# A change to a kernel

A Trainium2 kernel in raw Bass. Each change is traced through the code before it is run; then its result is given, and at the end why.

## The inputs

From the reference program:

~~~python
D_MODEL = 1024
BATCH = 1
SEQ = 256
DEPTH = 1
HEAD_DIM = 64
SWA_HEADS = 8
SWA_KV_HEADS = 2
SWA_WINDOW = 128
SWA_BLOCK = 128
RNN_WIDTH = D_MODEL
RNN_BLOCKS = 16
RNN_BLOCK_WIDTH = RNN_WIDTH // RNN_BLOCKS
RNN_CONV = 4
RGLRU_C = 8.0
MOBA_HEADS = 8
MOBA_BLOCK = 256
MOBA_TOPK = 3
NUM_BUCKETS = 32
MAX_DISTANCE = 2048
D_FF = 2816
FFN_CONV = 3
RMS_EPS = 1e-6
NEG_INF = -1e30
N_BRANCH = 3
SWA_Q = SWA_HEADS * HEAD_DIM
SWA_KV = SWA_KV_HEADS * HEAD_DIM
MOBA_W = MOBA_HEADS * HEAD_DIM
IN_WIDTHS = (SWA_Q, SWA_KV, SWA_KV, RNN_WIDTH, RNN_WIDTH, MOBA_W, MOBA_W, MOBA_W, N_BRANCH * D_MODEL)
IN_OFFSETS = tuple(sum(IN_WIDTHS[:i + 1]) for i in range(len(IN_WIDTHS) - 1))
D_IN = sum(IN_WIDTHS)
D_MIX = SWA_Q + RNN_WIDTH + MOBA_W
DEPTH_2 = 2
MEM_LEN = 256
CONV_D = D_MODEL
CONV_K = 31
N_HEADS = 8
V_DIM = 2 * HEAD_DIM
QK_D = N_HEADS * 2 * HEAD_DIM
ATTN_D = N_HEADS * V_DIM
Q_BLOCK = 128
N_BUCKETS = 32
MAX_DISTANCE_2 = 128
POOL_WINDOWS = (2, 4, 8, 16)
X_HEADS = 4
def setup_inputs(seed=0):
    out = dict(first_inputs(seed))
    for name, value in second_inputs(seed + 1).items():
        if name != "x":
            out[name + "_2"] = value
    return out
def setup_inputs(seed=0):
    import zlib
    import numpy as np
    out = dict(_drawn_inputs(seed))
    spreads = {}
    factors = {'norm_mix': 5.022,
     'norm_ffn': 2.702,
     'qnorm_a': 8.0,
     'knorm_a': 8.0,
     'sinks': 8.0,
     'rnn_conv_b': 7.56,
     'rnn_gate_a_b': 8.0,
     'rnn_gate_x_b': 8.0,
     'qnorm_c': 8.0,
     'knorm_c': 8.0,
     'ffn_conv_b': 6.599,
     'conv_dw_b_2': 2.894,
     'conv_ln_b_2': 6.385,
     'attn_lam_2': 5.036}
    for name, (base, spread) in spreads.items():
        noise = np.random.default_rng([zlib.crc32(name.encode()), seed]).standard_normal(out[name].shape)
        drawn = base * np.exp(spread * noise) if base else spread * noise
        out[name] = __import__('jax').numpy.asarray(drawn.astype(out[name].dtype))
    for name, factor in factors.items():
        out[name] = (out[name] * factor).astype(out[name].dtype)
    return out
~~~

## The kernel

This version passes the check below. Parts that the changes do not touch are left out, as marked.

~~~python
import math
from contextlib import ExitStack
import concourse.bass as bass
from concourse import mybir
F32 = mybir.dt.float32
F32R = mybir.dt.float32r
ALU = mybir.AluOpType
ACT = mybir.ActivationFunctionType
AX_X = mybir.AxisListType.X
P = 128
T = 256
TT = T // P
D = 1024
NF = D // P
DFF = 2816
HD = 64
LINE = 384
# ... lines 18 to 20 left out
CONV_K = 31
RNN_K = 4
FFN_K = 3
LAYERS = 2
UNIT_KT = 4
COLS = 256
RAW = 6
# ... lines 28 to 32 left out
W_IN_1 = dict(qa=(0, 512), ka=(512, 128), va=(640, 128), xr=(768, 1024), yr=(1792, 1024), qc=(2816, 512),
              kc=(3328, 512), vc=(3840, 512), g=(4352, 3072))
# ... lines 35 to 40 left out
        at = 0
# ... lines 42 to 60 left out
def plan(stop=None):
    S = []
# ... lines 63 to 71 left out
    def add(kind, **k):
        S.append((kind, k))
    def gemm(w, col, kts, x, evac, ft0=0, form="F", cols=COLS, side=(), src=None, **k):
# ... lines 75 to 78 left out
        for j in range(n):
            nk = min(per, kts - j * per)
            u = dict(k, n=len(units), w=w, col=col, kt0=j * per, nkt=nk, x=x, ft0=ft0, form=form, cols=cols,
                     pair=p["id"], first=j == 0, last=j == n - 1, src=src)
# ... lines 83 to 100 left out
        for kind, k in S:
# ... lines 102 to 104 left out
        for kind, k in S:
# ... lines 106 to 108 left out
        for kind, k in S:
# ... lines 110 to 117 left out
    def split(buf, gen, src, fts=NF, ft0=0, **k):
# ... lines 119 to 187 left out
        if cfg in ("swa", "moba"):
# ... lines 189 to 206 left out
    def done(tag):
        return stop == tag
    def residual(key, form, **k):
        xv[0] += 1
        pending.append(dict(key=key, form=form, v=xv[0], **k))
# ... lines 212 to 230 left out
    for n in range(3, NF):
        first, second, sums = mod_vector(n, initial, 2 * n)
# ... lines 233 to 237 left out
    add("turn_x")
# ... lines 239 to 241 left out
    add("log_exp")
    add("x_rstd")
# ... lines 244 to 249 stand in the diff
    add("adapt", key="b1h", rstd="b1x", shift=0, scale=1, norm="norm_mix", after=None, v=0)
    def z1(name, j, evac, form="F", cols=COLS, **k):
        gemm("w_in", W_IN_1[name][0] + j * COLS, NF, ("H", "b1h"), evac, form=form, cols=cols, **k)
    waiting, normed = [], []
    def qk_units(name, n, dst, gain):
# ... lines 255 to 314 left out
    def mod_slots(chunks):
        slots, behind = [], []
        for n in chunks:
            s = new_stat()
            first, second, sums = mod_vector(n, s, 0)
# ... lines 320 to 322 left out
    add("hankel", which=0, l=0, after=None)
    xy, swa_in, moba_in = collect(inputs_xy), collect(inputs_swa), collect(inputs_moba)
    moba_in = spread(moba_in, attention("swa", 4))
    moba_in.append(("hankel", dict(which=1, l=0, after=("scores", "swa", 3))))
    xr_units = 1 + max(i for i, (kind, _) in enumerate(xy) if kind == "evac_xr")
# ... lines 328 to 333 stand in the diff
    first = len(moba) * 3 // 7
    rest = xy[xr_units:] + swa_in + moba_in + spread(oa, moba[:first])
    rest = spread(rest, rnn_slots())
    rest += spread(collect(merge_b), moba[first:])
    def merge_c():
        split("G", "oc", "qc", fts=4, ft0=4)
# ... lines 340 to 381 left out
                add("gain", key=key, l=l, row=(1, 7)[i], tile="f2", after=("unit", units[-1]["n"]))
# ... lines 383 to 390 left out
    def mixer(l):
# ... lines 392 to 405 left out
        def queries_pool():
            after = readers.get("G")
# ... lines 408 to 441 left out
        add("gain", key=key, l=l, row=3, tile="m", after=("turned", f"diff{l}", 7, 0))
# ... lines 443 to 451 left out
        for c in range(4):
            start = len(S)
            gemm("w_out_2", c * COLS, NF, ("H", key + "o"), "evac_ytok", form="T", c=c, yk=key, l=l)
            if c in (1, 2):
                first = next(i for i in range(start, len(S)) if S[i][0] == "unit")
# ... lines 457 to 476 left out
        add("gain", key=key, l=l, row=5, tile="c", after=("unit", readers["M"]))
# ... lines 478 to 507 left out
def build(nc, a, out, scratch, marks, final, stop=None):
    steps, splits, raws, stat_before = plan(stop)
    ctx = ExitStack()
    sb = lambda name, shape, dt=F32: ctx.enter_context(nc.sbuf_tensor(name, shape, dt))
    RAWB = sb("raw_weights", [P, RAW, UNIT_KT, COLS])
# ... lines 513 to 516 left out
    RX, RY, RQ = sb("rstd_x", [P, T]), sb("rstd_y", [P, T]), sb("rstd_q", [P, 2, T])
    RT = sb("rstd_tok", [P, TT])
    ASQ = sb("small_squares", [P, 2, 2, T])
    CT = sb("param_cols", [P, NCOLS])
    HALFB = sb("half_gate_bias", [P, 2 * NF])
# ... lines 522 to 528 stand in the diff
    RYT = sb("rstd_y_tok", [P, TT])
    NM, DEN, RD, ES = sb("neg_max", [P, 4]), sb("den", [P, 4]), sb("rden", [P, 4]), sb("sink_exp", [P, 4])
    HH, HL = sb("h_hi", [P, NF, T], F32R), sb("h_lo", [P, NF, T], F32R)
    def overlay(**shapes):
        with ExitStack() as c:
            return {n: c.enter_context(nc.sbuf_tensor(n, *(s if isinstance(s, tuple) else (s,)), F32)
                                       if not isinstance(s, tuple) else nc.sbuf_tensor(n, s[0], s[1]))
# ... lines 536 to 545 stand in the diff
                   fe1=[P, 2, T], hf1=[P, 2, 2, T])
# ... lines 547 to 559 stand in the diff
    ROWS = ASQ[:, 0].rearrange("p a t -> p (a t)")[:, 0:T].rearrange("p (b q) -> p b q", b=TT)
    GAIN = {"f2": o_f2["gain_f"][:], "m": o_m["k"][:, 0:4, :].rearrange("p f t -> p (f t)"), "c": o_c["gain_c"][:]}
    RT8 = sb("adapt_gain", [P, NF])
    MGS = {"b1": SQ[:], "m": o_m["pu"][:]}
    last_x = max(k["v"] for kind, k in steps if kind == "update_x")
    GP = ctx.enter_context(nc.psum_tensor("gemm_ps", [P, 2, 2, 512], F32))
    PB = ctx.enter_context(nc.psum_tensor("misc_ps", [P, 4, 512], F32))
    GPF = GP[:].rearrange("p a b c -> p (a b c)")
    PBF = PB[:].rearrange("p a b -> p (a b)")
    STAT = PB[:, 3, :]
# ... lines 570 to 576 stand in the diff
        "pe_setup", "pool_setup"]
    sems = {n: ctx.enter_context(nc.semaphore(n)) for n in names}
    count = {}
    def up(name, reached=None, by=1):
        count[name] = count.get(name, 0) + by
        if reached is not None:
            marks[reached] = (name, count[name])
        return count[name]
    def mark(reached, name):
        marks[reached] = (name, count[name])
    def at(*reached):
        assert reached in marks or not final, reached
        return marks.get(reached, (None, 1))[1]
    def done(reached):
        assert reached in marks or not final, reached
        name, value = marks.get(reached, (names[0], 1))
        return sems[name], value
# ... lines 594 to 600 left out
    BUF = {"x": X, "y": Y, "qa": o_b1["qa"], "ka": o_b1["ka"], "qc": o_b1["qc"], "kc": o_b1["kc"], "va": o_b1["va"],
# ... lines 602 to 610 left out
    def unit_of(buf, i, u):
        if u["cols"] <= COLS:
# ... lines 613 to 618 stand in the diff
            kt = i // 2 if cfg == "swa" else i
            vcol = (lambda m: (i // 2) * HD) if cfg == "swa" else (lambda m: (2 * i + m) * HD)
# ... lines 621 to 634 stand in the diff
                    v=[[v[:, b, (2 * i + f) * P:(2 * i + f + 1) * P] for b in (0, 1)] for f in (0, 1)],
                    hank=None, E=o_c["e3"], PT=o_c["pt3"], o=q[:, 2 * i:2 * i + 2, :], causal=False, pack="cross",
                    hname=None)
    def scores_at(c, qt, m, nk):
        return PB[:, qt, 0:nk] if c["maps"] == 1 else PB[:, m, P * qt:P * qt + nk]
# ... lines 640 to 645 left out
    def ready_of(k):
        src, f, gen = k["src"], k["f"], k["gen"]
# ... lines 648 to 666 left out
    def _(sp):
# ... lines 668 to 670 left out
        src = {"norm_mix": a["norm_mix"], "norm_ffn": a["norm_ffn"], "b_mod": a["b_mod"],
               "rnn_conv_w": a["rnn_conv_w"], "rnn_conv_b": a["rnn_conv_b"], "gate_a_b": a["rnn_gate_a_b"],
               "gate_x_b": a["rnn_gate_x_b"], "lambda": a["rnn_lambda"], "ffn_conv_w": a["ffn_conv_w"],
               "ffn_conv_b": a["ffn_conv_b"]}
# ... lines 675 to 679 left out
        def load_rows(tiles, sem, mark):
            for i in tiles:
                for name, at_, n in ROW_TILES[i][1]:
# ... lines 683 to 689 left out
                    first = used.get(name, 0)
                    used[name] = first + n
                    flat = bass.AP(tensor=ap.tensor, offset=ap.offset + first * P, ap=[[P, n], [1, P]])
                    sp.dma_start(o_set["rows"][at_:at_ + n, i, :], flat).then_inc(sems[sem], 16)
                    up(sem, mark, by=16)
        for u in raws:
            r = u["raw"]
            if r == RAW:
                sp.dma_start(IDENT[:], a["ident"]).then_inc(sems["ident_in"], 16)
                up("ident_in", ("ident",), by=16)
# ... lines 700 to 707 stand in the diff
                load_rows(range(1, len(ROW_TILES)), "rows_in2", ("rows2",))
            if r >= RAW:
                sp.wait_ge(*done(("free", r - RAW)))
            w = W_DRAM[u["w"]](u).rearrange("(k p) n -> p k n", p=P)
            if u["src"] == "mod":
                sp.dma_start(mod_raw(r), w[:, :, u["col"]:u["col"] + P]).then_inc(sems[f"raw_landed{r % RAW}"], 16)
# ... lines 714 to 716 left out
            dst = RAWB[:, r % RAW, 0:u["nkt"], :] if u["src"] == "dup" else unit_of(RAWB, r % RAW, u)
            sem = f"raw_landed{r % RAW}"
# ... lines 719 to 729 left out
            sp.dma_start(out[0].rearrange("(t p) d -> p t d", p=P)[:, :, s], XT[:, :, s]).then_inc(sems["y_out"], 16)
            up("y_out", by=16)
        sp.wait_ge(sems["y_out"], count["y_out"])
    @block.tensor
    def _(pe):
# ... lines 735 to 742 left out
                pe.wait_ge(sems["vec_split"], at("split", "H", k["key"], f - 4))
# ... lines 744 to 775 left out
        def pe_unit(u):
# ... lines 777 to 783 left out
                    pe.wait_ge(sems["vec_setup"], at("x", 0, 3))
            ps = GP[:, u["pair"] % 2, :, :]
# ... lines 786 to 816 left out
        def pe_window(k):
            ps, u, g = STAT.rearrange("p (a t) -> p a t", a=2), BUF["pt"], k["g"]
            stat_free(k["s"])
            pe.wait_ge(*done(("tm", "pt", k["l"], g * COLS)))
            pe.wait_ge(sems["windows_in"], at("win", k["l"]))
# ... lines 822 to 827 left out
        def pe_params(k):
            if k["part"] == 0:
                pe.wait_ge(sems["ident_in"], at("ident"))
# ... lines 831 to 837 stand in the diff
            t.then_inc(sems["pe_setup"], 1)
            up("pe_setup", ("rows_T", k["part"]))
        def pe_turn_x(k):
            pe.wait_ge(sems["x_in"], at("xtok"))
# ... lines 842 to 851 left out
            pe.wait_ge(sems["vec_setup"], at("cc"))
# ... lines 853 to 861 left out
            pe.wait_ge(sems["vec_mod"], at("mod_partial", k["turn"]))
# ... lines 863 to 869 left out
            pe.wait_ge(sems["bias_in"], at("bias_in"))
            pe.wait_ge(sems["vec_setup"], at("relb"))
            pe.wait_ge(sems["act_norm"], at("rstd", "b1x"))
            pe.wait_ge(sems["act_setup"], at("cols", 0))
# ... lines 874 to 881 left out
            pe.wait_ge(sems["vec_setup"], at("ones"))
# ... lines 883 to 888 left out
            pe.wait_ge(sems["vec_setup"], at("ones"))
# ... lines 890 to 902 left out
        def pe_qk_norm(k):
            stat_free(k["s"])
            pe.wait_ge(sems["act_drain"], at("asq", k["dst"], k["ft"]))
            pe.wait_ge(sems["consts_in"], at("consts"))
            mm = pe.matmul(STAT[:, :], HEADS[:], ASQ[:, k["b"]].rearrange("p a t -> p (a t)"), start=True, stop=True)
            mm.then_inc(sems["pe_norm"], 1)
            up("pe_norm", ("stat", k["s"]))
        def pe_scores(k):
            c = att(k["cfg"], k["i"])
# ... lines 912 to 921 stand in the diff
            elif k["cfg"][:4] == "diff":
                pe.wait_ge(sems["vec_drain"], at("fm", "q", int(k["cfg"][-1]), k["i"] // 2 * 2))
# ... lines 924 to 926 left out
            for qt in range(2):
                nk = P * (qt + 1) if c["causal"] else T
                for m in range(c["maps"]):
                    ps = scores_at(c, qt, m, nk)
                    if c["pack"] == "cross":
                        for f in (0, 1):
# ... lines 933 to 940 stand in the diff
            c, m = att(k["cfg"], k["i"]), k["m"]
            pe.wait_ge(sems["vec_attn"], at("probs", k["cfg"], k["i"]))
# ... lines 943 to 952 left out
            mm.then_inc(sems["pe_attn"], 1)
            up("pe_attn", ("turned", k["cfg"], k["i"], m))
        def pe_pv(k):
# ... lines 956 to 961 left out
            PT = c["PT"]
# ... lines 963 to 972 left out
            mm.then_inc(sems["pe_attn"], 1)
# ... lines 974 to 980 left out
            mm.then_inc(sems["pe_attn"], 1)
# ... lines 982 to 985 left out
            pe.wait_ge(sems["blocks_in"], at("blocks"))
            pe.wait_ge(sems["pool_setup"], at("bd_zero"))
# ... lines 988 to 1007 left out
            pe.wait_ge(sems["mem_in"], at("memt", k["l"]))
# ... lines 1009 to 1022 left out
        parts = dict(unit=pe_unit, warm=pe_warm, window=pe_window, params=pe_params, turn_x=pe_turn_x, mod=pe_mod, mod_col=pe_mod_col, bias=pe_bias, stat=pe_stat, x_stat=pe_x_stat, turn_h=pe_turn_h, x_tok=pe_x_tok, x_row=pe_x_row,
# ... lines 1024 to 1026 left out
        for kind, k in steps:
# ... lines 1028 to 1030 left out
    def _(act):
# ... lines 1032 to 1046 left out
        def act_setup(k):
            act.wait_ge(sems["c_in"], at("c_in"))
            act.activation(o_set["sgc"][:], o_set["c_cols"][:], ACT.Tanh, scale=0.5).then_inc(sems["act_setup"], 1)
            act.wait_ge(sems["act_setup"], up("act_setup", ("c_tanh",)))
        def act_params(k):
# ... lines 1052 to 1054 left out
                act.copy(CT[:, at_:at_ + n], PBF[:, i * P:i * P + n]).then_inc(sems["act_setup"], 1)
                act.wait_ge(sems["act_setup"], up("act_setup", ("cols", k["part"])))
            if k["part"] == 0:
                act.activation(o_set["spt"][:, 0, :], col("lambda", 0, 8), ACT.Abs).then_inc(sems["act_setup"], 1)
                act.wait_ge(sems["act_setup"], up("act_setup"))
                act.activation(o_set["spt"][:, 0, :], o_set["spt"][:, 0, :], ACT.Exp, scale=-1.0).then_inc(sems["act_setup"], 1)
                act.wait_ge(sems["act_setup"], up("act_setup", ("sp_exp",)))
                act.mul(HALFB[:, 0:8], col("gate_a_b", 0, 8), 0.5).then_inc(sems["act_setup"], 1)
                act.wait_ge(sems["act_setup"], up("act_setup"))
                act.mul(HALFB[:, 8:16], col("gate_x_b", 0, 8), 0.5).then_inc(sems["act_setup"], 1)
                act.wait_ge(sems["act_setup"], up("act_setup", ("half_bias",)))
                act.wait_ge(sems["vec_setup"], at("lam_sum"))
                act.activation(o_set["lams"][:], o_set["lams"][:], ACT.Exp).then_inc(sems["act_setup"], 1)
                act.wait_ge(sems["act_setup"], up("act_setup", ("lam_exp",)))
# ... lines 1069 to 1076 stand in the diff
            p = k["p"]
            of_x = k["src"] == "x"
            squares = SQ if of_x else o_c["msq"]
            act.wait_ge(*done(("x", k["v"], p) if of_x else ("memf", k["key"][:2], p // 2)))
# ... lines 1081 to 1089 left out
            act.wait_ge(sems["vec_setup"], at("eps"))
# ... lines 1091 to 1094 left out
        def act_adapt(k):
            for f in range(NF):
                act.wait_ge(sems["vec_norm"], at("adapted", k["key"], f))
                if k["after"] is not None:
                    act.wait_ge(sems["gemm_done"], at("unit", k["after"]))
                act.activation(HH[:, f, :], Y[:, f, :], ACT.Identity, bias=MODC[:, 8 * k["shift"] + f:8 * k["shift"] + f + 1]).then_inc(sems["act_split"], 1)
                up("act_split", ("split_hi", "H", k["key"], f))
        def act_split(k):
            h = xbuf(k["buf"], k["gen"])[0]
            f = k["f"]
# ... lines 1105 to 1110 stand in the diff
            act.activation(h[:, k["ft0"] + f, :], src, ACT.Copy, scale=col(c[0], c[1] + f) if c else scale).then_inc(sems["act_split"], 1)
            up("act_split", ("split_hi", k["buf"], k["gen"], k["ft0"] + f))
        def act_evac_y(k):
            act.wait_ge(sems["gemm_done"], at("unit", k["last_unit"]))
            ft = k["ft"]
            act.copy(Y[:, ft:ft + 2, :], slot(k["id"])).then_inc(sems["act_drain"], 1)
# ... lines 1117 to 1130 left out
        def act_y_rstd(k):
            n, bias = (4.0, EPS[:, 2:3]) if k["half"] else (1.0, EPS[:, 0:1])
# ... lines 1133 to 1172 left out
            act.copy(BUF[k["dst"]][:, :, k["c0"]:k["c0"] + k["cols"]], GP[:, k["id"] % 2, :, 0:k["cols"]]).then_inc(sems["act_drain"], 1)
            up("act_drain", ("evac", k["id"]))
            mark(("tm", k["dst"], 0), "act_drain")
        def act_softmax(k):
            c = att(k["cfg"], k["i"])
            act.wait_ge(sems["vec_attn"], at("max", k["cfg"], k["i"]))
            for qt in range(2):
                nk = P * (qt + 1) if c["causal"] else T
                for m in range(c["maps"]):
                    j = 2 * qt + m
                    act.activation(c["E"][:, qt, m, 0:nk], scores_at(c, qt, m, nk), ACT.Exp, bias=NM[:, j:j + 1], accum_out=DEN[:, j:j + 1]).then_inc(sems["act_attn"], 1)
# ... lines 1184 to 1189 left out
            act.wait_ge(sems["pe_attn"], at("turned", k["cfg"], k["i"], m))
            n = 512 if c["pack"] == "cross" else 384
            act.copy(c["PT"][:, m * n:(m + 1) * n], TURN[:, 0:n]).then_inc(sems["act_attn"], 1)
# ... lines 1193 to 1195 left out
                act.wait_ge(sems["pe_attn"], at("o_ps", k["cfg"], k["i"]))
# ... lines 1197 to 1199 left out
            act.wait_ge(sems["pe_attn"], at("stat", k["s"]))
# ... lines 1201 to 1222 left out
        def act_rnn_gate(k):
            f = k["f"]
            act.wait_ge(sems["pe_rnn"], at("gates", f))
            act.wait_ge(sems["act_setup"], at("half_bias"))
            if f >= 2:
                act.wait_ge(sems["vec_rnn"], at("m2", f - 2))
            for g in range(2):
                act.activation(o_b1["rg"][:, f % 2, g, :], STAT[:, g * T:(g + 1) * T], ACT.Tanh, scale=0.5,
                               bias=HALFB[:, 8 * g + f:8 * g + f + 1]).then_inc(sems["act_rnn"], 1)
# ... lines 1232 to 1269 left out
        def act_up1(k):
# ... lines 1271 to 1277 left out
            act.copy(o_f1["up"][:, v, :, FFN_K - 1:], slot(k["id"])).then_inc(sems["act_drain"], 1)
# ... lines 1279 to 1281 left out
            for i in range(2):
                f = 22 * v + 2 * j + i
                act.activation(o_f1["uc"][:, j % 2, v, i, :], slot(k["id"])[:, i, :], ACT.Identity,
                               scale=col("ffn_conv_w", 44 * (FFN_K - 1) + f),
                               bias=col("ffn_conv_b", f)).then_inc(sems["act_drain"], 1)
# ... lines 1287 to 1298 left out
                act.activation(CV[:, f, :], o_m["zp"][:, f, 0:T], ACT.Identity, scale=col(f"dw{k['l']}", f), bias=col(f"dw_b{k['l']}", f)).then_inc(sems["act_conv"], 1)
# ... lines 1300 to 1331 left out
        parts = dict(setup=act_setup, params=act_params, bias=act_bias, log_exp=act_log_exp, square=act_square, x_rstd=act_x_rstd, rstd=act_rstd, adapt=act_adapt,
                     split=act_split, evac_y=act_evac_y, evac_ytok=act_ytok, y_rstd=act_y_rstd, x_tok=act_x_tok, x_rstd_tok=act_x_rstd_tok, x_row=act_x_row, evac_qk=act_evac_qk, qk_norm=act_qk_norm,
# ... lines 1334 to 1336 left out
                     hid_split=act_hid_split, conv31=act_conv31, cln_mean=act_cln_mean, cln_var=act_cln_var,
                     cln_out=act_cln_out, window=act_window, evac_pool_w=act_evac_pool_w)
        for kind, k in steps:
# ... lines 1340 to 1352 left out
    def _(dve):
# ... lines 1354 to 1365 left out
            dve.wait_ge(sems["act_setup"], at("c_tanh"))
            sg = o_set["sgc"][:]
            dve.scalar_tensor_tensor(out=sg, in0=sg, scalar=1.0, in1=o_set["c_cols"][:], op0=ALU.add, op1=ALU.mult).then_inc(sems["vec_setup"], 1)
            dve.wait_ge(sems["vec_setup"], up("vec_setup"))
            dve.tensor_scalar(CC[:], sg, 0.5, None, ALU.mult).then_inc(sems["vec_setup"], 1)
            dve.wait_ge(sems["vec_setup"], up("vec_setup", ("cc",)))
            dve.memset(ONES[:], 1.0).then_inc(sems["vec_setup"], 1)
            dve.wait_ge(sems["vec_setup"], up("vec_setup", ("ones",)))
            dve.memset(EPS[:, 0:1], RMS_EPS).then_inc(sems["vec_setup"], 1)
            dve.wait_ge(sems["vec_setup"], up("vec_setup"))
            dve.memset(EPS[:, 1:2], LN_EPS).then_inc(sems["vec_setup"], 1)
            dve.wait_ge(sems["vec_setup"], up("vec_setup"))
            dve.memset(EPS[:, 2:3], 4 * RMS_EPS).then_inc(sems["vec_setup"], 1)
            dve.wait_ge(sems["vec_setup"], up("vec_setup", ("eps",)))
            dve.memset(o_set["relb"][32:33, :], 1.0).then_inc(sems["vec_setup"], 1)
            dve.wait_ge(sems["vec_setup"], up("vec_setup", ("relb",)))
            dve.wait_ge(sems["small_in"], at("small"))
            dve.tensor_scalar(SINK[:], o_set["sinks_in"][:], -1.0, None, ALU.mult).then_inc(sems["vec_setup"], 1)
            dve.wait_ge(sems["vec_setup"], up("vec_setup"))
            lam = o_set["lamb"][:].rearrange("p (a two d) -> p a two d", two=2, d=HD)
            dve.tensor_tensor(o_set["lamp"][:], lam[:, :, 0, :], lam[:, :, 1, :], ALU.mult).then_inc(sems["vec_setup"], 1)
            dve.wait_ge(sems["vec_setup"], up("vec_setup"))
            dve.tensor_reduce(o_set["lams"][:], o_set["lamp"][:], AX_X, ALU.add).then_inc(sems["vec_setup"], 1)
            dve.wait_ge(sems["vec_setup"], up("vec_setup", ("lam_sum",)))
        def vec_turn_x(k):
# ... lines 1391 to 1393 left out
                dve.tensor_copy(X[:, 2 * p:2 * p + 2, :].rearrange("p f t -> p (f t)"), GPF[:, 2 * p * T:(2 * p + 2) * T]).then_inc(sems["vec_setup"], 1)
                dve.wait_ge(sems["vec_setup"], up("vec_setup", ("x", 0, p)))
            dve.wait_ge(sems["act_setup"], at("sp_exp"))
            e, y, y2, s, t = (o_set["spt"][:, i, :] for i in range(5))
            dve.tensor_scalar(y, e, 2.0, None, ALU.add).then_inc(sems["vec_setup"], 1)
# ... lines 1399 to 1427 left out
        def vec_params(k):
# ... lines 1429 to 1431 left out
            dve.wait_ge(sems["act_setup"], at("cols", 1))
            g = col("qk_gain", 0, 4)
            for i, by in enumerate((HD ** -0.5, 1.0, HD ** -0.5, 1.0)):
                dve.tensor_scalar(QG[:, i:i + 1], g[:, i:i + 1], by, None, ALU.mult).then_inc(sems["vec_setup"], 1)
                dve.wait_ge(sems["vec_setup"], up("vec_setup"))
# ... lines 1437 to 1442 stand in the diff
            acc, raw = ACC[:, u["turn"] % 2, :], RAWB[:, u["raw"] % RAW]
            dve.wait_ge(*done(("landed", u["raw"])))
            if u["half"] == 0 and u["turn"] >= 2:
                dve.wait_ge(sems["pe_mod"], at("mod_added", u["turn"] - 2))
            for kt in range(UNIT_KT):
                c = CC[:, u["kt0"] + kt:u["kt0"] + kt + 1]
                if kt == 0 and u["half"] == 0:
                    dve.tensor_scalar(acc, raw[:, kt, :], c, None, ALU.mult).then_inc(sems["vec_mod"], 1)
# ... lines 1451 to 1455 left out
        def vec_mod_sum(k):
            s = slice(k["first"], k["first"] + k["count"])
            dve.wait_ge(sems["pe_mod"], at("mod_cols", k["s"]))
            dve.wait_ge(sems["act_setup"], at("cols", 0))
            dve.tensor_tensor(MODC[:, s], STAT[:, 0:k["count"]], col("b_mod", k["first"], k["count"]), ALU.add).then_inc(sems["vec_mod"], 1)
            dve.wait_ge(sems["vec_mod"], up("vec_mod", ("stat_read", k["s"])))
        def vec_adapt(k):
# ... lines 1463 to 1465 left out
            dve.wait_ge(sems["vec_norm"], up("vec_norm"))
# ... lines 1467 to 1474 stand in the diff
                    if g < 0:
# ... lines 1476 to 1478 left out
                    dve.scalar_tensor_tensor(out=HL[:, g, :], in0=Y[:, g, :], scalar=MODC[:, c:c + 1], in1=HH[:, g, :], op0=ALU.add, op1=ALU.subtract).then_inc(sems["vec_norm"], 1)
                    up("vec_norm", ("split", "H", k["key"], g))
        def vec_split(k):
# ... lines 1482 to 1558 left out
        def vec_softmax(k):
# ... lines 1560 to 1562 left out
            for qt in range(2):
                nk = P * (qt + 1) if c["causal"] else T
# ... lines 1565 to 1587 left out
            E = c["E"]
            if c["pack"] == "diff":
# ... lines 1590 to 1593 left out
                for qt in range(2):
                    nk = P * (qt + 1)
                    dve.tensor_scalar(E[:, qt, 1, 0:nk], E[:, qt, 1, 0:nk], RD[:, 2 * qt + 1:2 * qt + 2], None, ALU.mult).then_inc(sems["vec_attn"], 1)
                    second.append(up("vec_attn"))
                for qt in range(2):
                    nk = P * (qt + 1)
# ... lines 1600 to 1602 left out
            else:
                for qt in range(2):
                    nk = P * (qt + 1) if c["causal"] else T
# ... lines 1606 to 1769 left out
        def vec_conv31(k):
            l = k["l"]
            pair = (k["f"], k["f"] + 1)
# ... lines 1773 to 1819 left out
        def vec_mem_turn(k):
            half = k["half"]
            dve.wait_ge(sems["pe_norm"], at("mem_ps", k["l"], half))
# ... lines 1823 to 1829 stand in the diff
                     evac_gate=vec_evac_gate, evac_branch=vec_evac_branch, evac_ffn_gate=vec_ffn_gate,
                     evac_ffn_val=vec_ffn_val, evac_up1=vec_up1, pads2=vec_pads2,
                     evac_glu=vec_glu, window=vec_window, evac_pool_w=vec_pool_w,
                     cln_mean=vec_cln_mean, cln_out=vec_cln_out, mem_turn=vec_mem_turn)
        for kind, k in steps:
# ... lines 1835 to 1847 left out
    def _(pool):
        def pool_setup(k):
            pool.dma_start(o_set["sinks_in"][:], bass.AP(tensor=a["sinks"].tensor, offset=0, ap=[[0, P], [1, 8]])).then_inc(sems["small_in"], 16)
            up("small_in", by=16)
            pool.dma_start(o_set["lamb"][:], bass.AP(tensor=a["attn_lam_2"].tensor, offset=0, ap=[[0, P], [1, LAYERS * 4 * HD]])).then_inc(sems["small_in"], 16)
            up("small_in", ("small",), by=16)
            pool.dma_start(o_set["onehot"][:], a["onehot"]).then_inc(sems["bias_in"], 16)
            up("bias_in", by=16)
            pool.dma_start(o_set["relb"][0:32, 0:16], a["rel_bias"]).then_inc(sems["bias_in"], 16)
# ... lines 1857 to 1878 stand in the diff
            pool.memset(o_b1["bd"][:], 0.0).then_inc(sems["pool_setup"], 1)
            pool.wait_ge(sems["pool_setup"], up("pool_setup", ("bd_zero",)))
            for g, n in enumerate(("rnn_gate_a_w", "rnn_gate_x_w")):
                w = a[n][0].rearrange("(f two) k n -> two k f n", two=2)
                for h in range(2):
                    pool.dma_start(o_b1["bd"][h * HD:(h + 1) * HD, :, g, h * HD:(h + 1) * HD], w[h]).then_inc(sems["blocks_in"], 16)
                    up("blocks_in", ("blocks",), by=16)
        def pool_hid_split(k):
# ... lines 1887 to 1889 left out
            pool.wait_ge(sems["act_ffn"], at("hid_hi", k["gen"], k["j"]))
            pool.tensor_tensor(l_[:, s, :], src, h[:, s, :], ALU.subtract).then_inc(sems["hidden_rest"], 1)
            up("hidden_rest", ("split", "HID", k["gen"], 2 * k["j"]))
            mark(("split", "HID", k["gen"], 2 * k["j"] + 1), "hidden_rest")
        def pool_gain(k):
            pool.wait_ge(*done(k["after"]))
            src = a["norm_g_2"][k["l"], k["row"]]
            pool.dma_start(GAIN[k["tile"]], bass.AP(tensor=src.tensor, offset=src.offset, ap=[[0, P], [1, D]])).then_inc(sems["gain_in"], 16)
            up("gain_in", ("gain", k["key"]), by=16)
        def pool_mem_load(k):
# ... lines 1900 to 1906 stand in the diff
    ctx.close()
OUT_SHAPE = (1, T, D)
def shape_constants():
# ... lines 1910 to 1932 left out
    return {"ident": np.eye(P, dtype=np.float32), "flip": np.ascontiguousarray(np.eye(P, dtype=np.float32)[::-1]),
            "headsum": heads, "onehot": np.ascontiguousarray(onehot), "windows": windows}
def declare(nc, arrays):
# ... lines 1936 to 1942 stand in the diff
    from concourse.bass_utils import run_bass_kernel_spmd
    arrays = {n: np.ascontiguousarray(v) for n, v in inputs.items()} | shape_constants()
# ... lines 1945 to 1950 left out
~~~

## The check

Each version is built for the chip and then run in the instruction-level simulator with its race detector on. The run must end, and the outputs must be finite and agree with the reference within bounds. A version can fail by a data race, a semaphore race, a deadlock, NaN or inf, wrong values, a read of memory that it has not written, or a refusal by the build. The simulator fills memory that was never written with NaN and refuses most reads of bytes that still belong to an earlier tile.

## Change 1, to the kernel above

~~~diff
--- before.py
+++ after.py
@@ -244,6 +244,7 @@
     S += first_mods[8:16]
     add("bias")
     S += first_mods[16:-1]
+    add("bias_rest")
     for m in range(AHEAD):
         add("presplit", m=m)
     S += first_mods[-1:]
@@ -328,6 +329,7 @@
     S += xy[:xr_units]
     def oa_part():
         split("G", "oa", "qa", fts=4)
+        add("hankel_late", after=("split", "G", "oa", 3))
         merge_ab()
     oa = collect(oa_part)
     moba = attention("moba", 4)
@@ -522,7 +524,9 @@
     MODC = sb("mod_cols", [P, 48])
     ACC = sb("mod_partial", [P, 2, COLS])
     CC, SP4, QG = sb("silu_c", [P, NF]), sb("softplus4", [P, NF]), sb("qk_gains", [P, 4])
-    ONES, IDENT, FLIP, HEADS = (sb(n, [P, P]) for n in ("ones", "ident", "flip", "headsum"))
+    ONES, IDENT = (sb(n, [P, P]) for n in ("ones", "ident"))
+    FLIP = sb("flip", [P, P], F32R)
+    HEADS = sb("headsum", [P, P])
     EPS = sb("eps", [P, 4])
     LAM, SINK = sb("neg_lam", [P, LAYERS]), sb("neg_sinks", [P, 8])
     SX, SY, SS = sb("x_sums", [P, TT]), sb("y_sums", [P, TT, 4]), sb("y_sum", [P, TT])
@@ -536,10 +540,10 @@
                     for n, s in shapes.items()}
     R = F32R
     o_set = overlay(rows=[P, len(ROW_TILES), P], xtok=[P, TT, D], onehot=[33, 3, LINE], relb=[33, 24],
-                    lines=[8, 3, LINE], lamb=[P, LAYERS * 4 * HD], lamp=[P, LAYERS * 2, HD], lams=[P, LAYERS * 2],
+                    lines_hi=([8, 3, LINE], R), lines_lo=([8, 3, LINE], R), lamb=[P, LAYERS * 4 * HD], lamp=[P, LAYERS * 2, HD], lams=[P, LAYERS * 2],
                     spt=[P, 6, NF], sgc=[P, NF], sinks_in=[P, 8], c_cols=[P, NF])
     o_b1 = overlay(gh=([P, NF, T], R), gl=([P, NF, T], R), qa=[P, 4, T], ka=[P, 2, T], va=[P, TT, 128],
-                   qc=[P, 4, T], kc=[P, 4, T], vc=[P, TT, 512], hank1=[P, 8, T], e1=[P, 2, 2, 2, T], pt1=[P, 768],
+                   qc=[P, 4, T], kc=[P, 4, T], vc=[P, TT, 512], hank1=([P, 8, T], R), e1=[P, 2, 2, 2, T], pt1=[P, 768],
                    xr=[P, NF, RNN_K - 1 + T], xc=[P, NF, T], s_all=[P, NF, T], rg=[P, 2, 2, T],
                    gt1=[P, 2, 2, T], bd=[P, NF, 2, P])
     o_f1 = overlay(hidh=([P, 22, T], R), hidl=([P, 22, T], R), up=[P, 2, 2, T + FFN_K - 1], uc=[P, 2, 2, 2, T],
@@ -547,13 +551,15 @@
     o_f2 = overlay(hidh2=([P, 22, T], R), hidl2=([P, 22, T], R), fa=[P, 2, 2, T], fe=[P, 2, 2, T], fb=[P, 2, T],
                    hf=[P, 2, 2, T], gain_f=[P, D])
     o_m = overlay(gh2=([P, NF, T], R), gl2=([P, NF, T], R), q=[P, NF, T], k=[P, NF, T], v=[P, TT, D],
-                  hank2=[P, 8, T], e2=[P, 2, 2, T], pt2=[P, 384], zp=[P, NF, CONV_K - 1 + T],
+                  hank2=([P, 8, T], R), e2=[P, 2, 2, T], pt2=[P, 384], zp=[P, NF, CONV_K - 1 + T],
                   pu=[P, NF, T], tmp2=[P, NF, T], gt2=[P, 2, 2, T], bt2=[P, 2, T],
                   win=[P, 4, T + P])
     o_c = overlay(mh=([P, NF, T], R), ml=([P, NF, T], R), xq=[P, NF, T], xk=[P, NF, T], xv=[P, TT, D],
                   e3=[P, 2, 2, T], pt3=[P, 2 * 512], memt=[P, TT, D], memf=[P, NF, T],
                   msq=[P, NF, T], rm=[P, T], gain_c=[P, D])
     o_b1["bt1"] = o_b1["rg"][:, 0]
+    o_b1["hank_late"] = overlay(below_late=[P, 4 * NF, T // 2], hank_late=([P, 4, T], R))["hank_late"]
+    o_m["hank2_rest"] = overlay(below_rest=[P, 18032], hank2_rest=([P, 8, T], R))["hank2_rest"]
     XT = Y[:].rearrange("p f t -> p (f t)").rearrange("p (b d) -> p b d", b=TT)
     YT = X[:].rearrange("p f t -> p (f t)").rearrange("p (b d) -> p b d", b=TT)
     CV = X
@@ -570,7 +576,7 @@
     TURN = PB[:, 2, :]
     PV = PB[:, 2, :]
     names = [f"raw_landed{i}" for i in range(RAW)] + [
-        "consts_in", "ident_in", "x_in", "bias_in", "small_in", "windows_in", "hankel_in", "gain_in", "line_out", "mem_in", "rows_in", "blocks_in", "y_out",
+        "consts_in", "ident_in", "x_in", "bias_in", "small_in", "windows_in", "hankel_in", "gain_in", "line_out", "flip_in", "hankel_late_in", "mem_in", "rows_in", "blocks_in", "y_out",
         "weights_rounded", "weights_rest", "gemm_done", "act_drain", "vec_drain", "act_norm", "vec_norm", "pe_norm",
         "act_attn", "vec_attn", "pe_attn", "act_rnn", "vec_rnn", "pe_rnn", "act_ffn", "vec_ffn", "act_split",
         "vec_split", "act_conv", "vec_conv", "hidden_rest", "vec_mod", "c_in", "rows_in2", "act_gelu", "vec_gelu", "pe_mod", "act_setup", "vec_setup",
@@ -613,6 +619,12 @@
             return buf[:, i, 0:u["nkt"], 0:u["cols"]]
         wide = buf[:, i].rearrange("p k n -> p (k n)").rearrange("p (k n) -> p k n", n=u["cols"])
         return wide[:, 0:u["nkt"], :]
+    def bias_of(cfg, h):
+        if cfg == "swa":
+            return o_b1["hank1"][:, h, :], o_b1["gl"][:, h, :]
+        if cfg == "moba":
+            return o_b1["hank1"][:, h, :], o_b1["gh"][:, 4 + h, :] if h < 4 else o_b1["hank_late"][:, h - 4, :]
+        return o_m["hank2"][:, h, :], o_m["hank2_rest"][:, h, :]
     def att(cfg, i):
         if cfg in ("swa", "moba"):
             q, k, v = (o_b1["qa"], o_b1["ka"], o_b1["va"]) if cfg == "swa" else (o_b1["qc"], o_b1["kc"], o_b1["vc"])
@@ -621,14 +633,14 @@
             return dict(maps=2, q=[q[64 * m:64 * m + 64, i, :] for m in (0, 1)],
                         k=[k[64 * m:64 * m + 64, kt, :] for m in (0, 1)],
                         v=[[v[:, b, vcol(m):vcol(m) + HD] for b in (0, 1)] for m in (0, 1)],
-                        hank=o_b1["hank1"], head=[2 * i, 2 * i + 1], E=o_b1["e1"][:, i % 2], PT=o_b1["pt1"], o=q[:, i, :],
-                        causal=True, pack="pair", hname=("hank", 0 if cfg == "swa" else 1, 0))
+                        hank=[bias_of(cfg, 2 * i), bias_of(cfg, 2 * i + 1)], E=o_b1["e1"][:, i % 2], PT=o_b1["pt1"], o=q[:, i, :],
+                        causal=True, pack="pair", hname=("hank", 0, 0) if cfg == "swa" else ("hank", 1, 0) if i < 2 else ("hank_late",))
         l = int(cfg[-1])
         if cfg[:4] == "diff":
             q, k, v = o_m["q"], o_m["k"], o_m["v"]
             return dict(maps=2, q=[q[64 * m:64 * m + 64, i, :] for m in (0, 1)],
                         k=[k[64 * m:64 * m + 64, i, :] for m in (0, 1)],
-                        v=[[v[:, b, i * P:(i + 1) * P] for b in (0, 1)]], hank=o_m["hank2"], head=[i, i],
+                        v=[[v[:, b, i * P:(i + 1) * P] for b in (0, 1)]], hank=[bias_of(cfg, i)] * 2,
                         E=o_m["e2"], PT=o_m["pt2"], o=q[:, i, :], causal=True, pack="diff", hname=("hank", 2, l))
         q, k, v = o_c["xq"], o_c["xk"], o_c["xv"]
         return dict(maps=1, q=[[q[:, 2 * i + f, :] for f in (0, 1)]], k=[[k[:, 2 * i + f, :] for f in (0, 1)]],
@@ -700,8 +712,6 @@
                 load_rows((0,), "rows_in", ("rows",))
                 sp.dma_start(o_set["xtok"][:], a["x"][0].rearrange("(t p) d -> p t d", p=P)).then_inc(sems["x_in"], 16)
                 up("x_in", ("xtok",), by=16)
-                sp.dma_start(FLIP[:], a["flip"]).then_inc(sems["consts_in"], 16)
-                up("consts_in", by=16)
                 sp.dma_start(HEADS[:], a["headsum"]).then_inc(sems["consts_in"], 16)
                 up("consts_in", ("consts",), by=16)
             if r == 2 * NF + 3:
@@ -831,7 +841,7 @@
                 pe.wait_ge(sems["rows_in"], at("rows"))
             else:
                 pe.wait_ge(sems["rows_in2"], at("rows2"))
-                pe.wait_ge(sems["act_setup"], at("lines_read"))
+                pe.wait_ge(sems["vec_setup"], at("lines_lo"))
             for i in ((0,) if k["part"] == 0 else range(1, len(ROW_TILES))):
                 n = ROW_TILES[i][0]
                 t = pe.transpose(PBF[:, i * P:i * P + n], o_set["rows"][0:n, i, :], IDENT[0:n, 0:n])
@@ -912,10 +922,16 @@
             if state["scores"] is not None:
                 pe.wait_ge(sems["act_attn"], at("exps", *state["scores"]))
             else:
-                pe.wait_ge(sems["act_setup"], at("lines_read"))
+                pe.wait_ge(sems["vec_setup"], at("lines_lo"))
             state["scores"] = (k["cfg"], k["i"])
             if c["hname"] is not None:
-                pe.wait_ge(sems["hankel_in"], at(*c["hname"]))
+                pe.wait_ge(sems["flip_in"], at("flip"))
+                pe.wait_ge(sems["hankel_late_in" if c["hname"] == ("hank_late",) else "hankel_in"], at(*c["hname"]))
+                for m in range(c["maps"]):
+                    for n, part in enumerate(c["hank"][m]):
+                        for qt in range(2):
+                            nk = P * (qt + 1)
+                            pe.matmul(scores_at(c, qt, m, nk), FLIP[:], part[:, T - nk:T], start=n == 0 and qt == 0, stop=False, skip_group_check=True)
             if k["cfg"] in ("swa", "moba"):
                 pe.wait_ge(sems["vec_norm"], at("qk", "qa" if k["cfg"] == "swa" else "qc", k["i"] // 2 * 2))
                 pe.wait_ge(sems["vec_norm"], at("qk", "ka", 0))
@@ -933,8 +949,7 @@
                             mm = pe.matmul(ps, c["q"][0][f][:, qt * P:(qt + 1) * P], c["k"][0][f], start=f == 0,
                                            stop=f == 1)
                     else:
-                        pe.matmul(ps, c["q"][m][:, qt * P:(qt + 1) * P], c["k"][m][:, 0:nk], start=True, stop=False)
-                        mm = pe.matmul(ps, FLIP[:], c["hank"][:, c["head"][m], T - nk:T], start=False, stop=True)
+                        mm = pe.matmul(ps, c["q"][m][:, qt * P:(qt + 1) * P], c["k"][m][:, 0:nk], start=False, stop=True, skip_group_check=True)
             mm.then_inc(sems["pe_attn"], 1)
             up("pe_attn", ("scores", k["cfg"], k["i"]))
         def pe_turn(k):
@@ -1069,8 +1084,8 @@
         def act_bias(k):
             act.wait_ge(sems["pe_setup"], at("lines_ps"))
             for i in range(3):
-                act.copy(o_set["lines"][:, i, :], PB[0:8, i, 0:LINE]).then_inc(sems["act_setup"], 1)
-                act.wait_ge(sems["act_setup"], up("act_setup", ("lines_read",)))
+                act.copy(o_set["lines_hi"][:, i, :], PB[0:8, i, 0:LINE]).then_inc(sems["act_setup"], 1)
+                up("act_setup", ("lines_hi",))
         def act_log_exp(k):
             act.preload_act_table_set("natural_log_exp_and_others")
         def act_square(k):
@@ -1105,6 +1120,8 @@
             act.wait_ge(*done(ready_of(k)))
             if k["after"] is not None:
                 act.wait_ge(sems["gemm_done"], at("unit", k["after"]))
+            if k["gen"] == "ob" and f == 4:
+                act.wait_ge(sems["pe_attn"], at("scores", "moba", 1))
             src = source(k)
             c = k.get("col")
             scale = 0.5 if k.get("half") else 1.0
@@ -1437,6 +1454,11 @@
             for l in range(LAYERS):
                 dve.tensor_scalar(col(f"subln{l}"), col(f"subln{l}"), 1.0 - lam_init(l), None, ALU.mult).then_inc(sems["vec_setup"], 1)
                 dve.wait_ge(sems["vec_setup"], up("vec_setup"))
+        def vec_bias_rest(k):
+            dve.wait_ge(sems["act_setup"], at("lines_hi"))
+            for i in range(3):
+                dve.tensor_tensor(o_set["lines_lo"][:, i, :], PB[0:8, i, 0:LINE], o_set["lines_hi"][:, i, :], ALU.subtract).then_inc(sems["vec_setup"], 1)
+                up("vec_setup", ("lines_lo",))
         def vec_mod(u):
             if u["by"] == "tensor":
                 return
@@ -1467,8 +1489,9 @@
             dve.tensor_tensor(a8, a8, col(k["norm"], 0, 8), ALU.mult).then_inc(sems["vec_norm"], 1)
             dve.wait_ge(sems["vec_norm"], up("vec_norm"))
             dve.wait_ge(sems["act_norm"], at("rstd", k["rstd"]))
-            dve.wait_ge(sems["line_out"], at("lines_out"))
             for f in range(NF):
+                if f == NF - 1:
+                    dve.wait_ge(sems["line_out"], at("lines_out"))
                 dve.scalar_tensor_tensor(out=Y[:, f, :], in0=X[:, f, :], scalar=a8[:, f:f + 1], in1=RX[:], op0=ALU.mult, op1=ALU.mult).then_inc(sems["vec_norm"], 1)
                 up("vec_norm", ("adapted", k["key"], f))
                 for g in ((f - 1,) if f < NF - 1 else (f - 1, f)):
@@ -1823,7 +1846,7 @@
             dve.tensor_copy(o_c["memf"][:, 4 * half:4 * half + 4, :].rearrange("p f t -> p (f t)"),
                             PBF[:, 0:1024]).then_inc(sems["vec_norm"], 1)
             up("vec_norm", ("memf", f"l{k['l']}", half))
-        parts = dict(setup=vec_setup, params=vec_params, turn_x=vec_turn_x, mod=vec_mod, mod_sum=vec_mod_sum, adapt=vec_adapt, split=vec_split,
+        parts = dict(setup=vec_setup, bias_rest=vec_bias_rest, params=vec_params, turn_x=vec_turn_x, mod=vec_mod, mod_sum=vec_mod_sum, adapt=vec_adapt, split=vec_split,
                      residual=vec_residual, evac_ytok=vec_ytok, update_x=vec_update_x, row_wide=vec_row_wide, rstd_cols=vec_rstd_cols, evac_qk=vec_evac_qk, qk_norm=vec_qk_norm,
                      evac_scaled=vec_scaled, evac_v2=vec_v2, softmax=vec_softmax, pv=vec_pv, subln=vec_subln,
                      pads1=vec_pads1, pads_f1=vec_pads_f1, rnn_conv=vec_rnn_conv, rnn_in=vec_rnn_in, rnn_mult=vec_rnn_mult, evac_yr=vec_evac_yr, gelu=vec_gelu, conv31=vec_conv31, rnn_scan=vec_rnn_scan,
@@ -1857,22 +1880,37 @@
             up("bias_in", by=16)
             pool.dma_start(o_set["relb"][0:32, 16:24], a["rel_bias_2"]).then_inc(sems["bias_in"], 16)
             up("bias_in", ("bias_in",), by=16)
-        def pool_bias(k):
-            pool.wait_ge(sems["act_setup"], at("lines_read"))
-            pool.dma_start(scratch.rearrange("i h j -> h i j"), o_set["lines"][:]).then_inc(sems["line_out"], 16)
+            pool.dma_start(FLIP[:], a["flip"]).then_inc(sems["flip_in"], 16)
+            up("flip_in", ("flip",), by=16)
+        def pool_bias_rest(k):
+            pool.wait_ge(sems["act_setup"], at("lines_hi"))
+            pool.dma_start(scratch[0].rearrange("i h j -> h i j"), o_set["lines_hi"][:]).then_inc(sems["line_out"], 16)
+            up("line_out", by=16)
+            pool.wait_ge(sems["vec_setup"], at("lines_lo"))
+            pool.dma_start(scratch[1].rearrange("i h j -> h i j"), o_set["lines_lo"][:]).then_inc(sems["line_out"], 16)
             up("line_out", ("lines_out",), by=16)
+        def bias_rows(dst, part, which, first, n, reached, sem="hankel_in"):
+            src = bass.AP(tensor=scratch.tensor, offset=((part * 3 + which) * 8 + first) * LINE, ap=[[1, P], [LINE, n], [1, T]])
+            pool.dma_start(dst, src).then_inc(sems[sem], 16)
+            up(sem, reached, by=16)
         def pool_hankel(k):
             pool.wait_ge(sems["line_out"], at("lines_out"))
             pool.wait_ge(sems["vec_setup"], at("setup_end"))
             if k["after"] is not None:
                 pool.wait_ge(*done(k["after"]))
-            dst = o_m["hank2"] if k["which"] == 2 else o_b1["hank1"]
-            src = bass.AP(tensor=scratch.tensor, offset=k["which"] * 8 * LINE, ap=[[1, P], [LINE, 8], [1, T]])
-            pool.dma_start(dst[:], src).then_inc(sems["hankel_in"], 16)
-            up("hankel_in", ("hank", k["which"], k["l"]), by=16)
-            if k["which"] == 2:
+            which, reached = k["which"], ("hank", k["which"], k["l"])
+            bias_rows((o_m["hank2"] if which == 2 else o_b1["hank1"])[:], 0, which, 0, 8, None)
+            if which == 0:
+                bias_rows(o_b1["gl"][:], 1, which, 0, 8, reached)
+            if which == 1:
+                bias_rows(o_b1["gh"][:, 4:8, :], 1, which, 0, 4, reached)
+            if which == 2:
+                bias_rows(o_m["hank2_rest"][:], 1, which, 0, 8, reached)
                 pool.dma_start(o_m["win"][:], a["windows"]).then_inc(sems["windows_in"], 16)
                 up("windows_in", ("win", k["l"]), by=16)
+        def pool_hankel_late(k):
+            pool.wait_ge(*done(k["after"]))
+            bias_rows(o_b1["hank_late"][:], 1, 1, 4, 4, ("hank_late",), "hankel_late_in")
         def pool_blocks(k):
             pool.wait_ge(sems["line_out"], at("lines_out"))
             pool.wait_ge(sems["vec_setup"], at("setup_end"))
@@ -1900,7 +1938,7 @@
             pool.wait_ge(sems["vec_split"], at(*k["after"]))
             pool.dma_start(o_c["memt"][:], a["mem_2"][0].rearrange("(t p) d -> p t d", p=P)).then_inc(sems["mem_in"], 16)
             up("mem_in", ("memt", k["l"]), by=16)
-        parts = dict(setup=pool_setup, bias=pool_bias, hankel=pool_hankel, gain=pool_gain, mem_load=pool_mem_load, hid_split=pool_hid_split, pads1=pool_blocks)
+        parts = dict(setup=pool_setup, bias_rest=pool_bias_rest, hankel=pool_hankel, hankel_late=pool_hankel_late, gain=pool_gain, mem_load=pool_mem_load, hid_split=pool_hid_split, pads1=pool_blocks)
         for kind, k in steps:
             if kind in parts:
                 parts[kind](k)
@@ -1936,7 +1974,7 @@
     aps = {n: nc.dram_tensor(f"in_{n}_dram", v.shape, mybir.dt.from_np(v.dtype), kind="ExternalInput").ap()
            for n, v in arrays.items()}
     out = nc.dram_tensor("out_0_dram", OUT_SHAPE, F32, kind="ExternalOutput").ap()
-    return aps, out, nc.dram_tensor("bias_lines", (3, 8, LINE), F32, kind="Internal").ap()
+    return aps, out, nc.dram_tensor("bias_lines", (2, 3, 8, LINE), F32R, kind="Internal").ap()
 def kernel(**inputs):
     import numpy as np
     import concourse.bacc as bacc
~~~

### Trace

1. The hunks in order:
- Plan: a `bias_rest` step after `first_mods[16:-1]`, and a `hankel_late` step after the `oa` split.
- Tiles: `FLIP`, `hank1` and `hank2` become F32R. `lines` becomes `lines_hi` and `lines_lo`. Overlays `hank_late` and `hank2_rest` are new.
- Semaphores `flip_in` and `hankel_late_in` are new.
- `bias_of` and `att`: `hank` becomes a list of (hi, lo) pairs per map.
- SP: the `FLIP` load is removed and `consts_in` loses 16.
- PE: params part 1 and the first scores wait on `lines_lo`. Bias matmuls move ahead of q·k, with the start flag on the first only.
- ACT: `lines_hi` copies, and a wait in the `ob` split.
- DVE: `vec_bias_rest`, and the `line_out` wait moves inside the adapt loop.
- Pool: `FLIP` load, two line stores, hi and lo row loads.
- DRAM: scratch becomes (2, 3, 8, LINE) in F32R.

2. PSUM flags. `scores_at` gives bank m, columns 0:128 for qt 0 and 128:384 for qt 1. With n=0, qt=0 the start flag is true, so columns 0:128 are overwritten and the bank's written-bits are cleared in all four quadrants (M=128). With n=0, qt=1, start is false and the bits of 128:384 are clear, so they are overwritten. With n=1 both ranges add, and q·k adds with start false. The Trainium skill's PSUM page states this rule: the first matmul clears the whole 2 KiB bank, and later ones overwrite where the bit is clear. Both maps begin their own bank, so no stale sum remains.

3. Could the bias matmuls, now ahead of the `qk` or `fm` wait, overwrite banks 0 and 1 before a reader has finished? After the first trip, PE waits for `exps` of the previous scores, which follow that pair's max. For the first trip PE waits `lines_lo`, and `hankel_in`, whose loads wait `setup_end`. The mark for `setup_end` is left out. DVE's `vec_params` waits `("cols", 1)`, the ACT copy out of those banks. PE has also run the q projections earlier in its own order, and those need H splits made after earlier reads. No printed line shows an unordered reader.

4. Line buffers. ACT copies PB banks 0 to 2 into `lines_hi`, three increments, and the mark ends on the third. DVE waits `at("lines_hi")` before reading any bank, so ACT and DVE never share a bank here. PE params part 1 waits `lines_lo`, the third DVE increment, before writing PBF. Each DVE operation has one PSUM input and one SBUF input, which is legal. Does the added DVE step make a cycle? `bias_rest` waits on ACT's `bias` step, which precedes it. Params part 1 must come after `bias`; whether it comes before `bias_rest` is decided by a left-out line, and nothing printed puts it there.

5. Scratch. Two stores add 32 to `line_out`, and `lines_out` is marked at 32. Row reads use offset ((part·3 + which)·8 + first)·384. The farthest column is 127+255=382, under 384. For part 1, which 2, the base is 40 rows of the 48, plus 8 rows, which fits.

6. Does the F32R destination break a DMA rule? The DMA page says a float32r destination always casts and that casts are SWDGE only. `FLIP` and all row loads are issued by `pool.dma_start`, so this holds. SP no longer touches `FLIP`, and PE waits `flip_in` before its use. `HEADS` still carries the `consts` mark, now at 16.

7. Overlay `hank_late`: `below_late` is 32·128·4 = 16384 bytes. gh and gl take 16384, so `hank_late` lies exactly on `qa` (4096 bytes). The load waits `("split", "G", "oa", 3)`, the low half of the last `oa` split, the last reader of `qa` in view. PE waits `hankel_late_in` for moba pairs 2 and 3. The `oa` splits head that list, interleaved with the first 3/7 of the moba steps, and depend on swa only, so they need no moba pair 2.

8. gl as swa low rows: head h sits in gl[h]. Split `oa` f writes gl[f] after pv of pair f; head f is read by scores of pair f//2, no later than that. gl lies over `xtok` and `onehot` of the set-up overlay; `lines_out` follows the PE reads of `onehot`, and `setup_end` is on the counter that carries the x copies.

9. gh[4:8] as moba low rows for heads 0 to 3: loaded after swa scores 3. `oa` writes only gh[0:4]. `ob` at f=4 writes gh[4], while scores of moba 0 and 1 read it. ACT waits `("scores", "moba", 1)` at f=4 and runs f=5 to 7 after it in order. `merge_b` is placed after `moba[:first]`, so that score precedes it and the wait can be met. In `bias_of`, the conditional binds only to the second tuple element, so it returns the intended pair.

10. Does `hankel_in` admit a wrong wait? which 0 adds 32, which 1 reaches 64 after swa scores 3 have consumed 32, and the reached mark is on the second load. PE needs the full sum, so a partial count does not pass.

11. `hank2_rest`: 18032·4 = 72128. Sum for `o_m`: 40960 + 8192 + 4096 + 1536 + 9152 + 8192 = 72128, so it lies exactly on `tmp2`. Before it, `o_f1` ends near 65 KiB and `o_f2` at 63488. `o_c` tail bytes (`msq`, `rm`, `gain_c`) lie there, but `hank2` itself overlaps the later FFN's hidden buffers and so is loaded after that FFN. Who else uses `tmp2` during the diff scores is left out; no printed line shows it.

12. Moved `line_out` wait: f=0 to 6 write Y, HL and HH only, none in the overlays. The evacuations into qa and others need H tile 7, which follows the wait. That closes it.

13. Values: -1e30 splits into a rounded hi and a residual, both finite, and the zeros of `FLIP` keep products finite. hi plus lo restores the bias closely.

14. Forecast: nothing certain is found. The riskiest access is `hank2_rest` over `tmp2`, whose rival users are unprinted. Next is gh[4:8], closed by `act.wait_ge(sems["pe_attn"], at("scores", "moba", 1))`. A pass is expected, with a race over `tmp2` as the main remaining doubt.

Verdict before the run: it passes the check (chance of passing: 77 in 100).

### Result

The version passed the check. It also gave the right result on a Trainium2 chip.

## Why change 1 passed

A near version failed with a semaphore race:

~~~text
SemaphoreRace: Pool (I-33265) increments semaphore 112:hankel_in from 64 to 80 and is not ordered after PE (I-3072)'s wait for it >= 64, which can be met by Pool (I-33262) (incremented it to 48), Pool (I-33263) (incremented it to 64) and also by Pool (I-33263) (incremented it to 64) and this update: on hardware the wait may pass after either.
~~~

From that version to this one:

~~~diff
--- before.py
+++ after.py
@@ -577,5 +577,5 @@
     PV = PB[:, 2, :]
     names = [f"raw_landed{i}" for i in range(RAW)] + [
-        "consts_in", "ident_in", "x_in", "bias_in", "small_in", "windows_in", "hankel_in", "gain_in", "line_out", "flip_in", "mem_in", "rows_in", "blocks_in", "y_out",
+        "consts_in", "ident_in", "x_in", "bias_in", "small_in", "windows_in", "hankel_in", "gain_in", "line_out", "flip_in", "hankel_late_in", "mem_in", "rows_in", "blocks_in", "y_out",
         "weights_rounded", "weights_rest", "gemm_done", "act_drain", "vec_drain", "act_norm", "vec_norm", "pe_norm",
         "act_attn", "vec_attn", "pe_attn", "act_rnn", "vec_rnn", "pe_rnn", "act_ffn", "vec_ffn", "act_split",
@@ -927,5 +927,5 @@
             if c["hname"] is not None:
                 pe.wait_ge(sems["flip_in"], at("flip"))
-                pe.wait_ge(sems["hankel_in"], at(*c["hname"]))
+                pe.wait_ge(sems["hankel_late_in" if c["hname"] == ("hank_late",) else "hankel_in"], at(*c["hname"]))
                 for m in range(c["maps"]):
                     for n, part in enumerate(c["hank"][m]):
@@ -1890,8 +1890,8 @@
             pool.dma_start(scratch[1].rearrange("i h j -> h i j"), o_set["lines_lo"][:]).then_inc(sems["line_out"], 16)
             up("line_out", ("lines_out",), by=16)
-        def bias_rows(dst, part, which, first, n, reached):
+        def bias_rows(dst, part, which, first, n, reached, sem="hankel_in"):
             src = bass.AP(tensor=scratch.tensor, offset=((part * 3 + which) * 8 + first) * LINE, ap=[[1, P], [LINE, n], [1, T]])
-            pool.dma_start(dst, src).then_inc(sems["hankel_in"], 16)
-            up("hankel_in", reached, by=16)
+            pool.dma_start(dst, src).then_inc(sems[sem], 16)
+            up(sem, reached, by=16)
         def pool_hankel(k):
             pool.wait_ge(sems["line_out"], at("lines_out"))
@@ -1911,5 +1911,5 @@
         def pool_hankel_late(k):
             pool.wait_ge(*done(k["after"]))
-            bias_rows(o_b1["hank_late"][:], 1, 1, 4, 4, ("hank_late",))
+            bias_rows(o_b1["hank_late"][:], 1, 1, 4, 4, ("hank_late",), "hankel_late_in")
         def pool_blocks(k):
             pool.wait_ge(sems["line_out"], at("lines_out"))
~~~

The version could most easily have broken at the late low-row load. `pool_hankel_late` waits only on `("split", "G", "oa", 3)`; nothing in that wait says PE has passed its `hankel_in` wait for moba pairs 0 and 1, or that the loads this wait counts have landed.

In the near version this load also raised `hankel_in`. By count, I-33262 (to 48) and I-33263 (to 64) are the two `which == 1` loads, and I-33265 (64 to 80) is the late one. PE's wait for 64 (I-3072) could therefore be met partly by the late load. The message rejects that. The Trainium skill's DMA page gives the mechanism: each engine posts its own +1, so with two DMAs in flight on one semaphore a wait can pass before the earlier data has landed. PE could then read incomplete rows in `hank1`, whose load I-33262 the message's second set leaves out, or in `gh[:, 4:8]`; that harm on a chip is likely, not run.

Here `bias_rows(..., ("hank_late",), "hankel_late_in")` counts the late load apart, and PE picks that semaphore only for `("hank_late",)`. The step from 32 to 64 can stay on `hankel_in`, because the `which=1` load follows `("scores", "swa", 3)`, which PE signals after its waits for 32. Within one `which`, PE waits for the sum of both loads.

The trace in hindsight. Steps 7 and 10 come nearest: step 7 notes that PE waits `hankel_late_in`, and step 10 checks the shared count. Neither asks what would happen if the late load raised `hankel_in`, and step 14 names `hank2_rest` as riskiest instead.

Step 11, "`o_f1` ends near 65 KiB", is false: 45056 + 4128 + 8192 + 2048 + 4096 = 63520 bytes, about 62 KiB. Its 72128 recounts correctly. Step 9 says the scores of moba 0 and 1 read `gh[4]`; that tile holds head 0, which only pair 0 reads, while pair 1 reads `gh[6]` and `gh[7]`, and the wait covers both.

Left-out lines or guesses carry step 3 (`setup_end`), step 4 (place of params part 1), step 8 (`xtok` placement depends on `ROW_TILES`), steps 7 and 9 (where `spread` and the 3/7 cut put the moba scores) and step 11 (users of `tmp2`). The pass shows no detected fault there in the simulator, and the chip run gave the right result.

To carry over. When a change adds a DMA load to a semaphore already in use, check for every wait for the earlier counts that its issue is ordered after the wait or after the increments that the wait counts; if it is ordered after neither, its engine increments can meet that wait, so it needs one of those orderings added, a separate semaphore, or the wait raised to the sum that includes the new load.
